# A change to a kernel

A Trainium2 kernel in Tile. Each change is traced through the code before it is run; then its result is given, and at the end why.

## The inputs

From the reference program:

~~~python
D_MODEL = 1024
BATCH = 1
SEQ = 1024
DEPTH = 1
HGRN_EXPAND = 128
HGRN_WIDTH = D_MODEL
HGRN_HEADS = HGRN_WIDTH // HGRN_EXPAND
HGRN_HEAD_V = HGRN_WIDTH // HGRN_HEADS
HGRN_CHUNK = 16
POOL_WINDOWS = (2, 4, 8, 16)
POOL_GROUPS = len(POOL_WINDOWS)
POOL_WIDTH = D_MODEL
POOL_GROUP_DIM = POOL_WIDTH // POOL_GROUPS
D_FF = 4 * D_MODEL
IN_COLS = 4 * HGRN_WIDTH + POOL_WIDTH + 2 * D_MODEL
DEEPNORM_ALPHA = (2.0 * DEPTH) ** 0.25
DEEPNORM_BETA = (8.0 * DEPTH) ** -0.25
LN_EPS = 1e-5
RMS_EPS = 1e-6
kernel_name = "hgrn2_multiscale_pool_gated_hybrid_deepnorm"
_drawn_inputs = setup_inputs
def setup_inputs(seed: int = 0) -> dict:
    key = jax.random.key(seed)
    ks = jax.random.split(key, 15)
    f32 = jnp.float32
    nrm = lambda k, s: jax.random.normal(k, s, f32)
    return {
        "x": nrm(ks[0], (BATCH, SEQ, D_MODEL)),
        "w_in": nrm(ks[1], (DEPTH, D_MODEL, IN_COLS)) * D_MODEL ** -0.5,
        "lb_logits": nrm(ks[2], (DEPTH + 1, HGRN_WIDTH)) * 0.5,
        "hgrn_norm_g": 1.0 + 0.05 * nrm(ks[3], (DEPTH, HGRN_WIDTH)),
        "w_a": nrm(ks[4], (DEPTH, HGRN_WIDTH, D_MODEL)) * HGRN_WIDTH ** -0.5,
        "w_pool": nrm(ks[5], (DEPTH, POOL_GROUPS, POOL_GROUP_DIM, POOL_GROUP_DIM)) * POOL_GROUP_DIM ** -0.5,
        "pool_scale": 1.0 + 0.05 * nrm(ks[6], (DEPTH, POOL_WIDTH)),
        "w_out": nrm(ks[7], (DEPTH, D_MODEL, D_MODEL)) * (D_MODEL ** -0.5) * DEEPNORM_BETA,
        "ln1_g": 1.0 + 0.05 * nrm(ks[8], (DEPTH, D_MODEL)),
        "ln1_b": 0.02 * nrm(ks[9], (DEPTH, D_MODEL)),
        "w_up": nrm(ks[10], (DEPTH, D_MODEL, D_FF)) * D_MODEL ** -0.5,
        "w_down": nrm(ks[11], (DEPTH, D_FF, D_MODEL)) * (D_FF ** -0.5) * DEEPNORM_BETA,
        "ln2_g": 1.0 + 0.05 * nrm(ks[12], (DEPTH, D_MODEL)),
        "ln2_b": 0.02 * nrm(ks[13], (DEPTH, D_MODEL)),
    }
def setup_inputs(seed=0):
    import zlib
    import numpy as np
    out = dict(_drawn_inputs(seed))
    spreads = {}
    factors = {'lb_logits': 6.24, 'hgrn_norm_g': 8.0, 'pool_scale': 4.593, 'ln1_b': 2.727, 'ln2_b': 2.755}
    for name, (base, spread) in spreads.items():
        noise = np.random.default_rng([zlib.crc32(name.encode()), seed]).standard_normal(out[name].shape)
        drawn = base * np.exp(spread * noise) if base else spread * noise
        out[name] = __import__('jax').numpy.asarray(drawn.astype(out[name].dtype))
    for name, factor in factors.items():
        out[name] = (out[name] * factor).astype(out[name].dtype)
    return out
~~~

## The kernel

This version passes the check below.

~~~python
import math
from contextlib import ExitStack, nullcontext
import concourse.bass as bass
import concourse.tile as tile
from concourse import mybir
from concourse.masks import make_identity
from concourse._compat import with_exitstack
F32 = mybir.dt.float32
F32R = mybir.dt.float32r
U32 = mybir.dt.uint32
AF = mybir.ActivationFunctionType
ALU = mybir.AluOpType
_TC = dict(schedule_with_timeline_sim=True)
P = 128
S = 1024
D = 1024
FF = 4096
KT = D // P
HEADS = 8
HALF = 512
CH = HALF // P
SUB = 16
NB = HALF // SUB
HALO = 16
WINDOWS = (2, 4, 8, 16)
ALPHA = 2.0 ** 0.25
LN_EPS = 1e-5
RMS_EPS = 1e-6
QSCALE = float(P) ** -0.5
PSUM = bass.MemoryType.PSUM
@with_exitstack
def tile_hybrid_block(
    ctx: ExitStack,
    tc: tile.TileContext,
    x: bass.AP,
    w_in: bass.AP,
    lb_logits: bass.AP,
    hgrn_norm_g: bass.AP,
    w_a: bass.AP,
    w_pool: bass.AP,
    pool_scale: bass.AP,
    w_out: bass.AP,
    ln1_g: bass.AP,
    ln1_b: bass.AP,
    w_up: bass.AP,
    w_down: bass.AP,
    ln2_g: bass.AP,
    ln2_b: bass.AP,
    out: bass.AP,
):
    nc = tc.nc
    V, A, G, PE = nc.vector, nc.scalar, nc.gpsimd, nc.tensor
    x2, out2 = x[0], out[0]
    w_in, w_a, w_out, w_up, w_down, w_pool = (
        t[0] for t in (w_in, w_a, w_out, w_up, w_down, w_pool)
    )
    const = ctx.enter_context(tc.tile_pool(name="const", bufs=1))
    act = ctx.enter_context(tc.tile_pool(name="act", bufs=42))
    wp = ctx.enter_context(tc.tile_pool(name="wp", bufs=3))
    rows = ctx.enter_context(tc.tile_pool(name="rows", bufs=8))
    pp = ctx.enter_context(tc.tile_pool(name="pp", bufs=4, space=PSUM))
    seq = [0]
    def nm(s):
        seq[0] += 1
        return f"{s}_{seq[0]}"
    def act_tile():
        return act.tile([P, HALF], F32R, tag="act", name=nm("act"))
    def ps_tile(tag="pj", bufs=4):
        return pp.tile([P, HALF], F32, tag=tag, name=nm("ps_" + tag), bufs=bufs)
    def f(t):
        return t.bitcast(F32)
    def load_weight(src, shape, pool=None, tag="", bufs=3, urgent=True):
        n = shape[0] * shape[1]
        pool = pool or wp
        with tc.high_priority() if urgent else nullcontext():
            raw = wp.tile([P, 1024], F32, tag="raw", name=nm("raw"), bufs=2)
            hi = pool.tile([P, 1024], F32R, tag=tag + "wh", name=nm("wh"), bufs=bufs)
            lo = pool.tile([P, 1024], F32R, tag=tag + "wl", name=nm("wl"), bufs=bufs)
            nc.sync.dma_start(out=raw[:, :n].rearrange("p (a b) -> p a b", b=shape[1]), in_=src)
            A.copy(hi[:, :n], raw[:, :n])
            V.tensor_sub(lo[:, :n], raw[:, :n], f(hi[:, :n]))
        return tuple(t[:, :n].rearrange("p (a b) -> p a b", b=shape[1]) for t in (hi, lo))
    def load_cols(src, c0, kt=KT, ncols=P, **kw):
        return load_weight(src[:, c0 : c0 + ncols].rearrange("(k p) c -> p k c", p=P), (kt, ncols), **kw)
    def load_rows(src, r0, **kw):
        return load_weight(src[r0 : r0 + P, :].rearrange("p (k c) -> p k c", c=HALF), (2, HALF), **kw)
    def mm3(ps, terms):
        n = len(terms)
        for i, (wh, wl, xh, xl) in enumerate(terms):
            PE.matmul(ps, wh, xh, start=i == 0, stop=False)
            PE.matmul(ps, wh, xl, start=False, stop=False)
            PE.matmul(ps, wl, xh, start=False, stop=i == n - 1)
    def split_act(src):
        hi, lo = act_tile(), act_tile()
        A.copy(hi, src)
        V.tensor_sub(lo, src, f(hi))
        return hi, lo
    ident = const.tile([P, P], F32, name="ident")
    make_identity(nc, ident)
    cmask = const.tile([P, P], F32, name="cmask")
    G.memset(cmask, 1.0)
    G.affine_select(
        out=cmask, in_=cmask, compare_op=ALU.is_ge, fill=0.0, base=0,
        pattern=[[1, P]], channel_multiplier=-1,
    )
    starts = const.tile([P, NB, SUB], F32, name="starts")
    G.memset(starts, 0.0)
    G.memset(starts[:, :, 0:1], 1.0)
    eps_rms = const.tile([P, 1], F32, name="eps_rms")
    G.memset(eps_rms, RMS_EPS)
    eps_ln = const.tile([P, 1], F32, name="eps_ln")
    G.memset(eps_ln, LN_EPS)
    inv_n = const.tile([P, HALO], F32, name="inv_n")
    for i in range(HALO):
        G.memset(inv_n[:, i : i + 1], 1.0 / (i + 1))
    att = [const.tile([P, CH, P], F32, name=f"att{i}") for i in range(2)]
    for t in att:
        G.memset(t, 0.0)
    xh = [[None] * KT for _ in range(2)]
    xl = [[None] * KT for _ in range(2)]
    def split_x(u, rt, th, tl, step=CH, banks=False):
        for k in range(KT):
            th[u][k], tl[u][k] = act_tile(), act_tile()
        for c0 in range(0, CH, step):
            w = slice(c0 * P, (c0 + step) * P)
            for k in range(KT):
                ps = ps_tile("hg" if k % 2 and banks else "tr", 2)
                for c in range(c0, c0 + step):
                    PE.transpose(ps[:, c * P : (c + 1) * P], rt[c][:, k * P : (k + 1) * P], ident)
                A.copy(th[u][k][:, w], ps[:, w])
                V.tensor_sub(tl[u][k][:, w], ps[:, w], f(th[u][k][:, w]))
    rt = []
    for t in range(8):
        rt.append(rows.tile([P, D], F32, tag="rows", name=nm("xr")))
        nc.sync.dma_start(out=rt[t], in_=x2[t * P : (t + 1) * P, :])
        if t == 0:
            early = {D: load_cols(w_in, D, urgent=False)}
    split_x(0, rt[:CH], xh, xl, 2, True)
    early[0] = load_cols(w_in, 0, urgent=False)
    split_x(1, rt[CH:], xh, xl, CH, True)
    prm_r = const.tile([32, P], F32, name="prm_r")
    nc.sync.dma_start(out=prm_r[0:16, :], in_=lb_logits.rearrange("l (j p) -> (l j) p", p=P))
    nc.sync.dma_start(out=prm_r[16:24, :], in_=hgrn_norm_g[0].rearrange("(j p) -> j p", p=P))
    nc.sync.dma_start(out=prm_r[24:32, :], in_=pool_scale[0].rearrange("(j p) -> j p", p=P))
    prm = const.tile([P, 32], F32, name="prm")
    ps = ps_tile("tr", 2)
    PE.transpose(ps[:, 0:32], prm_r, ident[0:32, 0:32])
    V.tensor_copy(prm, ps[:, 0:32])
    g_col, pscale = prm[:, 16:24], prm[:, 24:32]
    lb = const.tile([P, 8], F32, name="lb")
    one_lb = const.tile([P, 8], F32, name="one_lb")
    e01 = const.tile([P, 16], F32, name="e01")
    V.tensor_max(lb, prm[:, 0:8], prm[:, 8:16])
    V.tensor_sub(e01[:, 0:8], prm[:, 0:8], lb)
    V.tensor_sub(e01[:, 8:16], prm[:, 8:16], lb)
    A.activation(e01, e01, AF.Exp)
    V.tensor_add(lb, e01[:, 0:8], e01[:, 8:16])
    V.reciprocal(lb, lb)
    V.tensor_mul(lb, lb, e01[:, 0:8])
    V.tensor_scalar(one_lb, lb, -1.0, 1.0, ALU.mult, ALU.add)
    with tc.tile_pool(name="tmp", bufs=1) as tmp:
        def tt(tag, bufs=1):
            return tmp.tile([P, HALF], F32, tag=tag, name=nm(tag), bufs=bufs)
        def tw(tag, bufs=1):
            return tmp.tile([P, HALO + HALF], F32, tag=tag, name=nm(tag), bufs=bufs)
        def small(tag, shape, bufs=2):
            return tmp.tile(shape, F32, tag=tag, name=nm(tag), bufs=bufs)
        def project(c0, evac):
            wh, wl = early[c0] if c0 in early else load_cols(w_in, c0)
            for u in range(2):
                ps = ps_tile()
                n = HALF // 2 if c0 == D and u == 0 else HALF
                for w in (slice(i, i + n) for i in range(0, HALF, n)):
                    mm3(ps[:, w], [(wh[:, k], wl[:, k], xh[u][k][:, w], xl[u][k][:, w]) for k in range(KT)])
                with tc.high_priority():
                    evac(u, ps)
        def head_inputs(h):
            fs, qs, og = [], [], []
            def ev_f(u, ps):
                t = tw("sig", 4)[:, :HALF]
                A.activation(t, ps, AF.Sigmoid)
                V.tensor_scalar(t, t, one_lb[:, h : h + 1], lb[:, h : h + 1], ALU.mult, ALU.add)
                fs.append(t)
            def ev_q(u, ps):
                t = tt("q", 3)
                A.activation(t, ps, AF.Sigmoid)
                V.scalar_tensor_tensor(t, ps, QSCALE, t, ALU.mult, ALU.mult)
                qs.append(t)
            def ev_og(u, ps):
                t = tt("og", 3)
                A.activation(t, ps, AF.Sigmoid)
                og.append(t)
            project(1 * D + h * P, ev_f)
            project(0 * D + h * P, ev_q)
            project(3 * D + h * P, ev_og)
            return fs, qs, og
        def pair_values(h):
            ws = [
                load_weight(
                    w_in[k4 * P : (k4 + 4) * P, 2 * D + h * P : 2 * D + (h + 2) * P].rearrange("(k p) c -> p k c", p=P),
                    (4, 2 * P),
                )
                for k4 in (0, 4)
            ]
            vs = []
            for u in range(2):
                v = tmp.tile([P, CH, 2, P], F32, tag="v", name=nm("v"), bufs=3)
                vs.append(v)
                for c2 in range(0, CH, 2):
                    ps = ps_tile()
                    for c in range(2):
                        w = slice((c2 + c) * P, (c2 + c + 1) * P)
                        mm3(ps[:, c * 2 * P : (c + 1) * 2 * P], [
                            (xh[u][k][:, w], xl[u][k][:, w], *(wt[:, k % 4] for wt in ws[k // 4])) for k in range(KT)
                        ])
                    with tc.high_priority():
                        A.copy(v[:, c2 : c2 + 2].rearrange("p c h d -> p (c h d)"), ps)
            return vs
        def blk(t):
            return t.rearrange("p (b s) -> p b s", s=SUB)
        def pair(t):
            return t.rearrange("p (b e s) -> p b e s", e=2, s=SUB)
        def half64(t, e):
            return t.rearrange("p (c e b s) -> p c e b s", e=2, b=2, s=2 * SUB)[:, :, e]
        def bc(a, shape):
            return a.unsqueeze(len(a.shape)).to_broadcast(shape)
        def hgrn(h, u, ft, q, v, og, state):
            fd = tt("tA")
            V.tensor_tensor_scan(fd, starts.rearrange("p b s -> p (b s)"), ft, 1.0, ALU.max, ALU.mult)
            V.tensor_scalar(ft, ft, -1.0, 1.0, ALU.mult, ALU.add)
            k = ft
            r = tt("tC")
            V.reciprocal(r, fd)
            T = small("T", [P, NB])
            G.tensor_copy(T, blk(fd)[:, :, SUB - 1])
            T2 = T.rearrange("p (b e) -> p b e", e=2)
            p32 = small("p32", [P, CH, 4])
            p32f = p32.rearrange("p c b -> p (c b)")
            G.tensor_mul(p32f, T2[:, :, 0], T2[:, :, 1])
            p64 = small("p64", [P, CH, 2])
            p32p = p32f.rearrange("p (b e) -> p b e", e=2)
            G.tensor_mul(p64.rearrange("p c e -> p (c e)"), p32p[:, :, 0], p32p[:, :, 1])
            dec = small("dec", [P, CH])
            G.tensor_mul(dec, p64[:, :, 0], p64[:, :, 1])
            eq = small("eq", [P, CH, 4])
            G.memset(eq[:, :, 0:1], 1.0)
            G.tensor_copy(eq[:, :, 1], p32[:, :, 0])
            G.tensor_copy(eq[:, :, 2], p64[:, :, 0])
            G.tensor_mul(eq[:, :, 3], p64[:, :, 0], p32[:, :, 2])
            ek = small("ek", [P, CH, 4])
            G.memset(ek[:, :, 3:4], 1.0)
            G.tensor_copy(ek[:, :, 2], p32[:, :, 3])
            G.tensor_copy(ek[:, :, 1], p64[:, :, 1])
            G.tensor_mul(ek[:, :, 0], p64[:, :, 1], p32[:, :, 1])
            V.tensor_mul(q, q, fd)
            kc = tt("tD")
            V.tensor_mul(kc, k, r)
            kr = tt("tE")
            V.tensor_mul(blk(kr), blk(kc), bc(T, [P, NB, SUB]))
            V.tensor_copy(pair(kc)[:, :, 0], pair(kr)[:, :, 0])
            qc = tt("tF")
            V.tensor_copy(pair(qc)[:, :, 1], pair(q)[:, :, 1])
            V.tensor_mul(
                pair(qc)[:, :, 0], pair(q)[:, :, 0],
                bc(pair(r)[:, :, 0, SUB - 1], [P, NB // 2, SUB]),
            )
            V.tensor_mul(pair(q)[:, :, 1], pair(q)[:, :, 1], bc(T2[:, :, 0], [P, NB // 2, SUB]))
            V.tensor_mul(pair(kr)[:, :, 0], pair(kr)[:, :, 0], bc(T2[:, :, 1], [P, NB // 2, SUB]))
            q64 = tmp.tile([P, CH, 2, 32], F32, tag="q64", name=nm("q64"))
            k64 = tmp.tile([P, CH, 2, 32], F32, tag="k64", name=nm("k64"))
            V.tensor_copy(q64[:, :, 0], half64(q, 1)[:, :, 0])
            V.tensor_mul(q64[:, :, 1], half64(q, 1)[:, :, 1], bc(p32[:, :, 2], [P, CH, 32]))
            V.tensor_copy(k64[:, :, 1], half64(kr, 0)[:, :, 1])
            V.tensor_mul(k64[:, :, 0], half64(kr, 0)[:, :, 0], bc(p32[:, :, 1], [P, CH, 32]))
            qi = tt("tA")
            b32 = lambda t: t.rearrange("p (b s) -> p b s", s=32)
            V.tensor_mul(b32(qi), b32(q), bc(eq.rearrange("p c b -> p (c b)"), [P, 16, 32]))
            ke = tt("tC")
            V.tensor_mul(b32(ke), b32(kr), bc(ek.rearrange("p c b -> p (c b)"), [P, 16, 32]))
            pt = ps_tile("tr", 2)
            for c in range(CH):
                PE.transpose(pt[:, c * P : (c + 1) * P], ke[:, c * P : (c + 1) * P], ident)
            ket = tt("tH")
            A.copy(ket, pt)
            ds = ps_tile("hg", 2)
            for c in range(CH):
                PE.matmul(ds[:, c * P : (c + 1) * P], ket[:, c * P : (c + 1) * P], v[:, c, h % 2], start=True, stop=True)
            st = tt("st", 2)
            for c in range(CH):
                o = st[:, c * P : (c + 1) * P]
                if state is None and c == 0:
                    V.tensor_copy(o, ds[:, 0:P])
                else:
                    prev = state[:, 3 * P :] if c == 0 else st[:, (c - 1) * P : c * P]
                    V.scalar_tensor_tensor(o, prev, dec[:, c : c + 1], ds[:, c * P : (c + 1) * P], ALU.mult, ALU.add)
            sc = ps_tile("hg", 2)
            for c in range(CH):
                w = slice(c * P, (c + 1) * P)
                PE.matmul(sc[:, w], kc[:, w], qc[:, w], start=True, stop=True)
            for c in range(CH):
                PE.matmul(
                    sc[0:64, c * P + 64 : (c + 1) * P],
                    k64[:, c].rearrange("p a b -> p (a b)"),
                    q64[:, c].rearrange("p a b -> p (a b)"),
                    start=True, stop=True,
                )
            for c in range(CH):
                for b in (0, 2):
                    lo = c * P + b * 32
                    PE.matmul(
                        sc[b * 32 : b * 32 + 32, lo + 32 : lo + 64],
                        kr[:, lo : lo + 32], q[:, lo + 32 : lo + 64], start=True, stop=True,
                    )
            at = att[(2 * h + u) % 2]
            V.copy_predicated(
                at, cmask.bitcast(U32).unsqueeze(1).to_broadcast([P, CH, P]),
                sc.rearrange("p (c t) -> p c t", t=P),
            )
            o = ps_tile("hg", 2)
            for c in range(CH):
                w = slice(c * P, (c + 1) * P)
                first = state is None and c == 0
                PE.matmul(o[:, w], at[:, c], v[:, c, h % 2], start=True, stop=first)
                if not first:
                    prev = state[:, 3 * P :] if c == 0 else st[:, (c - 1) * P : c * P]
                    PE.matmul(o[:, w], qi[:, w], prev, start=False, stop=True)
            ss = small("ss", [P, CH])
            on = tt("tH")
            for c in range(CH):
                w = slice(c * P, (c + 1) * P)
                A.activation(on[:, w], o[:, w], AF.Square, accum_out=ss[:, c : c + 1])
            A.activation(ss, ss, AF.Sqrt, bias=eps_rms, scale=1.0 / P)
            V.reciprocal(ss, ss)
            for c in range(CH):
                w = slice(c * P, (c + 1) * P)
                A.activation(on[:, w], o[:, w], AF.Copy, scale=ss[:, c : c + 1])
            pt = ps_tile("tr", 2)
            for c in range(CH):
                PE.transpose(pt[:, c * P : (c + 1) * P], on[:, c * P : (c + 1) * P], ident)
            V.scalar_tensor_tensor(og, pt, g_col[:, h : h + 1], og, ALU.mult, ALU.mult)
            return st, split_act(og)
        m = [None] * 8
        def apply_w_a(hp, parts):
            ws = [load_rows(w_a, (hp + i) * P) for i in range(2)]
            for j in range(8):
                if m[j] is None:
                    m[j] = rows.tile([P, S], F32, tag="rows", name=nm("m"))
            for u in range(2):
                for j in range(8):
                    ps = ps_tile()
                    mm3(ps, [
                        (*(w[:, j // CH, j % CH * P : (j % CH + 1) * P] for w in ws[i]), *parts[hp + i][u])
                        for i in range(2)
                    ])
                    mu = m[j][:, u * HALF : (u + 1) * HALF]
                    if hp == 0:
                        A.copy(mu, ps)
                    else:
                        V.tensor_add(mu, mu, ps)
        nxt = head_inputs(0)
        vs_nxt = pair_values(0)
        parts = {}
        for h in range(HEADS):
            fs, qs, og = nxt
            if h % 2 == 0:
                vs = vs_nxt
            state, parts[h] = None, []
            for u in range(2):
                state, hl = hgrn(h, u, fs[u], qs[u], vs[u], og[u], state)
                parts[h].append(hl)
            if h + 1 < HEADS:
                nxt = head_inputs(h + 1)
                if h % 2:
                    vs_nxt = pair_values(h + 1)
            if h >= 2 and h % 2 == 0:
                apply_w_a(h - 2, parts)
        def pool_inputs(g):
            pv = [[None, None], [None, None]]
            for i in range(2):
                def ev_pv(u, ps):
                    t = tw("sig", 4)
                    if u == 0:
                        G.memset(t[:, 0:HALO], 0.0)
                    else:
                        G.tensor_copy(t[:, 0:HALO], pv[i][0][:, HALF:])
                    A.copy(t[:, HALO:], ps)
                    pv[i][u] = t
                project(4 * D + (2 * g + i) * P, ev_pv)
            return pv
        pv = pool_inputs(0)
        apply_w_a(6, parts)
        merged = [[None] * KT for _ in range(2)]
        for g, win in enumerate(WINDOWS):
            if g:
                pv = pool_inputs(g)
            pl = [[None, None], [None, None]]
            for u in range(2):
                for i in range(2):
                    cur = pv[i][u]
                    for lev in range(g + 1):
                        s = 1 << lev
                        nx = tw("tA" if lev % 2 == 0 else "tC")
                        lo = 2 * s - 1
                        V.tensor_add(nx[:, lo:], cur[:, lo:], cur[:, lo - s : HALO + HALF - s])
                        cur = nx
                    pd = tt("tD")
                    V.scalar_tensor_tensor(pd, cur[:, HALO:], 1.0 / win, pv[i][u][:, HALO:], ALU.mult, ALU.subtract)
                    if u == 0:
                        V.tensor_mul(pd[:, : win - 1], cur[:, HALO : HALO + win - 1], inv_n[:, : win - 1])
                        V.tensor_sub(pd[:, : win - 1], pd[:, : win - 1], pv[i][u][:, HALO : HALO + win - 1])
                    hl = tmp.tile([P, 2, HALF], F32R, tag="v", name=nm("pl"), bufs=3)
                    hi, lo = hl[:, 0], hl[:, 1]
                    A.copy(hi, pd)
                    V.tensor_sub(lo, pd, f(hi))
                    pl[u][i] = (hi, lo)
            wph, wpl = load_cols(w_pool[g], 0, kt=2, ncols=256)
            for i in range(2):
                j = 2 * g + i
                gb = [None, None]
                def ev_gb(u, ps):
                    gb[u] = tt("og", 3)
                    A.activation(gb[u], ps, AF.Sigmoid)
                def ev_ga(u, ps):
                    t = tt("tE")
                    A.activation(t, ps, AF.Sigmoid)
                    mu = m[j][:, u * HALF : (u + 1) * HALF]
                    V.tensor_mul(mu, mu, t)
                project(6 * D + j * P, ev_gb)
                project(5 * D + j * P, ev_ga)
                for u in range(2):
                    ps = ps_tile()
                    mm3(ps, [
                        (wph[:, c, i * P : (i + 1) * P], wpl[:, c, i * P : (i + 1) * P], *pl[u][c])
                        for c in range(2)
                    ])
                    V.scalar_tensor_tensor(gb[u], ps, pscale[:, j : j + 1], gb[u], ALU.mult, ALU.mult)
                    mu = m[j][:, u * HALF : (u + 1) * HALF]
                    V.tensor_add(mu, mu, gb[u])
                    merged[u][j] = split_act(mu)
    with tc.tile_pool(name="mlp", bufs=1) as mp:
        lng = {}
        for name, src in (("g1", ln1_g), ("b1", ln1_b), ("g2", ln2_g), ("b2", ln2_b)):
            lng[name] = mp.tile([P, D], F32, tag="ln_" + name[0], name="ln_" + name)
            nc.scalar.dma_start(out=lng[name], in_=src.to_broadcast([P, D]))
        def stats(t, cc, st):
            V.bn_stats(st[:, cc], t[:, cc * HALF : (cc + 1) * HALF])
        def layer_norm(t, st, gk, bk, fast=False):
            mv = mp.tile([P, 4], F32, tag="lmv", name=nm("lmv"), bufs=4)
            mean, rstd = mv[:, 0:1], mv[:, 2:3]
            V.bn_aggr(mv[:, 0:2], st)
            A.activation(rstd, mv[:, 1:2], AF.Sqrt, bias=eps_ln)
            halves = [slice(i * HALF, (i + 1) * HALF) for i in range(2)]
            if fast:
                for w in halves:
                    V.scalar_tensor_tensor(t[:, w], t[:, w], mean, lng[gk][:, w], ALU.subtract, ALU.mult)
                V.reciprocal(rstd, rstd)
                for w in halves:
                    V.scalar_tensor_tensor(t[:, w], t[:, w], rstd, lng[bk][:, w], ALU.mult, ALU.add)
                return
            V.reciprocal(rstd, rstd)
            V.tensor_scalar(mv[:, 3:4], mean, rstd, -1.0, ALU.mult, ALU.mult)
            A.activation(t, t, AF.Identity, bias=mv[:, 3:4], scale=rstd)
            V.tensor_mul(t, t, lng[gk])
            G.tensor_add(t, t, lng[bk])
        def stat_tile():
            return mp.tile([P, 2, 6], F32, tag="lst", name=nm("lst"), bufs=8)
        moving = dict(pool=mp, tag="m", bufs=4)
        r = [None] * 8
        st1 = [None] * 8
        x1h = [[None] * KT for _ in range(2)]
        x1l = [[None] * KT for _ in range(2)]
        for cc in range(2):
            wo = []
            for k2 in range(0, KT, 2):
                hi, lo = load_weight(
                    w_out[k2 * P : (k2 + 2) * P, cc * HALF : (cc + 1) * HALF].rearrange("(k p) c -> p k c", p=P),
                    (2, HALF), **({} if cc == 0 and k2 < 6 else moving),
                )
                for k in range(2):
                    wo.append((hi[:, k], lo[:, k]))
            for t in range(8):
                u, c = divmod(t, CH)
                if cc == 0:
                    r[t] = rows.tile([P, D], F32, tag="rows", name=nm("r"))
                    st1[t] = stat_tile()
                    nc.sync.dma_start(out=r[t], in_=x2[t * P : (t + 1) * P, :])
                ps = ps_tile()
                w = slice(c * P, (c + 1) * P)
                mm3(ps, [(merged[u][k][0][:, w], merged[u][k][1][:, w], *wo[k]) for k in range(KT)])
                rc = r[t][:, cc * HALF : (cc + 1) * HALF]
                V.scalar_tensor_tensor(rc, rc, ALPHA, ps, ALU.mult, ALU.add)
                stats(r[t], cc, st1[t])
                if cc == 1:
                    layer_norm(r[t], st1[t], "g1", "b1", c >= CH - 2)
                    if c == CH - 1:
                        split_x(u, r[u * CH : t + 1], x1h, x1l)
        def up(ws, u):
            hs = []
            for wh, wl in ws:
                ps = ps_tile()
                mm3(ps, [(wh[:, k], wl[:, k], x1h[u][k], x1l[u][k]) for k in range(KT)])
                with tc.high_priority():
                    rl = mp.tile([P, HALF], F32, tag="rl", name=nm("rl"), bufs=3)
                    A.activation(rl, ps, AF.Relu)
                    V.tensor_mul(rl, rl, rl)
                    hs.append(split_act(rl))
            return hs
        def down(hs, wd, u, first, last):
            for c in range(CH):
                t = u * CH + c
                w = slice(c * P, (c + 1) * P)
                st = stat_tile() if last else None
                for cc in range(2):
                    ps = ps_tile("hg" if cc else "pj", 2 if cc else 4)
                    mm3(ps, [
                        (hh[:, w], hl[:, w], wh[:, cc], wl[:, cc])
                        for (hh, hl), (wh, wl) in zip(hs, wd)
                    ])
                    y = r[t][:, cc * HALF : (cc + 1) * HALF]
                    if first:
                        V.scalar_tensor_tensor(y, y, ALPHA, ps, ALU.mult, ALU.add)
                    else:
                        V.tensor_add(y, y, ps)
                    if last:
                        stats(r[t], cc, st)
                if last:
                    layer_norm(r[t], st, "g2", "b2", t == 7)
                    for i, q in enumerate((nc.sync, nc.scalar) if t == 7 else (nc.sync,)):
                        w = slice(i * HALF, (i + 1) * HALF if t == 7 else D)
                        q.dma_start(out=out2[t * P : (t + 1) * P, w], in_=r[t][:, w])
        NF = 2
        blocks = [range(i, i + NF) for i in range(0, FF // P, NF)]
        for fb in blocks[:-2]:
            ws = [load_cols(w_up, i * P) for i in fb]
            hs = [up(ws, u) for u in range(2)]
            wd = [load_rows(w_down, i * P, **moving) for i in fb]
            for u in range(2):
                down(hs[u], wd, u, fb[0] == 0, False)
        ws = [load_cols(w_up, i * P) for i in blocks[-2]]
        hs = [up(ws, u) for u in range(2)]
        ws = [load_cols(w_up, i * P) for i in blocks[-1]]
        wd = [
            load_rows(w_down, i * P, **moving)
            for b in blocks[-2:] for i in b
        ]
        for u in range(2):
            hs[u] += up(ws, u)
            down(hs[u], wd, u, False, True)
_INS = [
    "x", "w_in", "lb_logits", "hgrn_norm_g", "w_a", "w_pool", "pool_scale", "w_out",
    "ln1_g", "ln1_b", "w_up", "w_down", "ln2_g", "ln2_b",
]
_OUTS = [((1, 1024, 1024), "float32")]
def kernel(**inputs):
    import numpy as _np
    import concourse.bacc as _bacc
    import concourse.tile as _tile
    from concourse import mybir as _mybir
    from concourse.bass_utils import run_bass_kernel_spmd as _run
    nc = _bacc.Bacc("TRN2", target_bir_lowering=False, num_devices=1)
    arrays, args = {}, []
    for name in _INS:
        a = _np.ascontiguousarray(inputs[name])
        arrays[f"in_{name}_dram"] = a
        args.append(nc.dram_tensor(f"in_{name}_dram", a.shape, _mybir.dt.from_np(a.dtype), kind="ExternalInput").ap())
    for i, (shape, dtype) in enumerate(_OUTS):
        dt = _mybir.dt.from_np(_np.dtype(dtype))
        args.append(nc.dram_tensor(f"out_{i}_dram", shape, dt, kind="ExternalOutput").ap())
    with _tile.TileContext(nc, **_TC) as tc:
        tile_hybrid_block(tc, *args)
    r = _run(nc, [arrays], core_ids=[0])
    got = tuple(r.results[0][f"out_{i}_dram"] for i in range(len(_OUTS)))
    return got[0]
~~~

## The check

Each version is built for the chip and then run in the instruction-level simulator with its race detector on. The run must end, and the outputs must be finite and agree with the reference within bounds. A version can fail by a data race, a semaphore race, a deadlock, NaN or inf, wrong values, a read of memory that it has not written, or a refusal by the build. The simulator fills memory that was never written with NaN and refuses most reads of bytes that still belong to an earlier tile. Tile gives a tile its slot at its first write; tiles of one tag take their slots in the order in which the code first writes them, while other ready work may be reordered; a deadlock over slots is found when the kernel is built.

## Change 1, to the kernel above

~~~diff
--- before.py
+++ after.py
@@ -55,10 +55,14 @@
         t[0] for t in (w_in, w_a, w_out, w_up, w_down, w_pool)
     )
     const = ctx.enter_context(tc.tile_pool(name="const", bufs=1))
-    act = ctx.enter_context(tc.tile_pool(name="act", bufs=42))
-    wp = ctx.enter_context(tc.tile_pool(name="wp", bufs=3))
     rows = ctx.enter_context(tc.tile_pool(name="rows", bufs=8))
     pp = ctx.enter_context(tc.tile_pool(name="pp", bufs=4, space=PSUM))
+    hd = ctx.enter_context(tc.tile_pool(name="hd", bufs=1, space=bass.MemoryType.DRAM))
+    stat = ctx.enter_context(tc.tile_pool(name="stat", bufs=1))
+    act_scope = ExitStack()
+    act = act_scope.enter_context(tc.tile_pool(name="act", bufs=42))
+    w_scope = ExitStack()
+    wp = w_scope.enter_context(tc.tile_pool(name="wp", bufs=3, side="right"))
     seq = [0]
     def nm(s):
         seq[0] += 1
@@ -103,9 +107,6 @@
         out=cmask, in_=cmask, compare_op=ALU.is_ge, fill=0.0, base=0,
         pattern=[[1, P]], channel_multiplier=-1,
     )
-    starts = const.tile([P, NB, SUB], F32, name="starts")
-    G.memset(starts, 0.0)
-    G.memset(starts[:, :, 0:1], 1.0)
     eps_rms = const.tile([P, 1], F32, name="eps_rms")
     G.memset(eps_rms, RMS_EPS)
     eps_ln = const.tile([P, 1], F32, name="eps_ln")
@@ -113,9 +114,6 @@
     inv_n = const.tile([P, HALO], F32, name="inv_n")
     for i in range(HALO):
         G.memset(inv_n[:, i : i + 1], 1.0 / (i + 1))
-    att = [const.tile([P, CH, P], F32, name=f"att{i}") for i in range(2)]
-    for t in att:
-        G.memset(t, 0.0)
     xh = [[None] * KT for _ in range(2)]
     xl = [[None] * KT for _ in range(2)]
     def split_x(u, rt, th, tl, step=CH, banks=False):
@@ -158,7 +156,13 @@
     V.reciprocal(lb, lb)
     V.tensor_mul(lb, lb, e01[:, 0:8])
     V.tensor_scalar(one_lb, lb, -1.0, 1.0, ALU.mult, ALU.add)
-    with tc.tile_pool(name="tmp", bufs=1) as tmp:
+    with tc.tile_pool(name="tmp", bufs=1, side="right") as tmp:
+        starts = tmp.tile([P, NB, SUB], F32, name="starts")
+        G.memset(starts, 0.0)
+        G.memset(starts[:, :, 0:1], 1.0)
+        att = [tmp.tile([P, CH, P], F32, name=f"att{i}") for i in range(2)]
+        for t in att:
+            G.memset(t, 0.0)
         def tt(tag, bufs=1):
             return tmp.tile([P, HALF], F32, tag=tag, name=nm(tag), bufs=bufs)
         def tw(tag, bufs=1):
@@ -437,38 +441,60 @@
                     mu = m[j][:, u * HALF : (u + 1) * HALF]
                     V.tensor_add(mu, mu, gb[u])
                     merged[u][j] = split_act(mu)
-    with tc.tile_pool(name="mlp", bufs=1) as mp:
-        lng = {}
-        for name, src in (("g1", ln1_g), ("b1", ln1_b), ("g2", ln2_g), ("b2", ln2_b)):
-            lng[name] = mp.tile([P, D], F32, tag="ln_" + name[0], name="ln_" + name)
-            nc.scalar.dma_start(out=lng[name], in_=src.to_broadcast([P, D]))
-        def stats(t, cc, st):
-            V.bn_stats(st[:, cc], t[:, cc * HALF : (cc + 1) * HALF])
-        def layer_norm(t, st, gk, bk, fast=False):
-            mv = mp.tile([P, 4], F32, tag="lmv", name=nm("lmv"), bufs=4)
-            mean, rstd = mv[:, 0:1], mv[:, 2:3]
-            V.bn_aggr(mv[:, 0:2], st)
-            A.activation(rstd, mv[:, 1:2], AF.Sqrt, bias=eps_ln)
-            halves = [slice(i * HALF, (i + 1) * HALF) for i in range(2)]
-            if fast:
-                for w in halves:
-                    V.scalar_tensor_tensor(t[:, w], t[:, w], mean, lng[gk][:, w], ALU.subtract, ALU.mult)
-                V.reciprocal(rstd, rstd)
-                for w in halves:
-                    V.scalar_tensor_tensor(t[:, w], t[:, w], rstd, lng[bk][:, w], ALU.mult, ALU.add)
-                return
+    def stats(t, cc, st):
+        V.bn_stats(st[:, cc], t[:, cc * HALF : (cc + 1) * HALF])
+    def layer_norm(t, st, gamma, beta, fast=False):
+        mv = stat.tile([P, 4], F32, tag="lmv", name=nm("lmv"), bufs=4)
+        mean, rstd = mv[:, 0:1], mv[:, 2:3]
+        V.bn_aggr(mv[:, 0:2], st)
+        A.activation(rstd, mv[:, 1:2], AF.Sqrt, bias=eps_ln)
+        halves = [slice(i * HALF, (i + 1) * HALF) for i in range(2)]
+        if fast:
+            for w in halves:
+                V.scalar_tensor_tensor(t[:, w], t[:, w], mean, gamma[:, w], ALU.subtract, ALU.mult)
             V.reciprocal(rstd, rstd)
-            V.tensor_scalar(mv[:, 3:4], mean, rstd, -1.0, ALU.mult, ALU.mult)
-            A.activation(t, t, AF.Identity, bias=mv[:, 3:4], scale=rstd)
-            V.tensor_mul(t, t, lng[gk])
-            G.tensor_add(t, t, lng[bk])
-        def stat_tile():
-            return mp.tile([P, 2, 6], F32, tag="lst", name=nm("lst"), bufs=8)
+            for w in halves:
+                V.scalar_tensor_tensor(t[:, w], t[:, w], rstd, beta[:, w], ALU.mult, ALU.add)
+            return
+        V.reciprocal(rstd, rstd)
+        V.tensor_scalar(mv[:, 3:4], mean, rstd, -1.0, ALU.mult, ALU.mult)
+        A.activation(t, t, AF.Identity, bias=mv[:, 3:4], scale=rstd)
+        V.tensor_mul(t, t, gamma)
+        G.tensor_add(t, t, beta)
+    def stat_tile():
+        return stat.tile([P, 2, 6], F32, tag="lst", name=nm("lst"), bufs=8)
+    def ln_params(pool, **srcs):
+        out = []
+        for name, src in srcs.items():
+            out.append(pool.tile([P, D], F32, tag="ln_" + name, name="ln_" + name))
+            nc.scalar.dma_start(out=out[-1], in_=src.to_broadcast([P, D]))
+        return out
+    NP = FF // P // 2
+    hid = [[hd.tile([P, HALF], F32, tag=f"h{i}_{s}", name=f"h{i}_{s}") for s in range(7)] for i in range(NP)]
+    r = [None] * 8
+    xc = {name: [None] * CH for name in ("a11", "a12", "a22", "s1", "s2", "s3", "s4")}
+    xf = {name: [None] * CH for name in ("a11", "a12")}
+    def split(src, tile_of):
+        hi, lo = tile_of(), tile_of()
+        A.copy(hi, src)
+        V.tensor_sub(lo, src, f(hi))
+        return hi, lo
+    def transposed(u, k):
+        ps = ps_tile("tr", 2)
+        for c in range(CH):
+            PE.transpose(ps[:, c * P : (c + 1) * P], r[u * CH + c][:, k * P : (k + 1) * P], ident)
+        return ps
+    def first_tokens():
+        for k in range(KT):
+            name, kp = ("a11", "a12")[k // CH], k % CH
+            ps = transposed(0, k)
+            xc[name][kp] = split(ps, act_tile)
+            xf[name][kp] = f(act_tile())
+            A.copy(xf[name][kp], ps)
+    with tc.tile_pool(name="wo", bufs=1, side="right", reuse_waits="tile") as mp:
+        g1, b1 = ln_params(mp, g1=ln1_g, b1=ln1_b)
         moving = dict(pool=mp, tag="m", bufs=4)
-        r = [None] * 8
         st1 = [None] * 8
-        x1h = [[None] * KT for _ in range(2)]
-        x1l = [[None] * KT for _ in range(2)]
         for cc in range(2):
             wo = []
             for k2 in range(0, KT, 2):
@@ -491,61 +517,185 @@
                 V.scalar_tensor_tensor(rc, rc, ALPHA, ps, ALU.mult, ALU.add)
                 stats(r[t], cc, st1[t])
                 if cc == 1:
-                    layer_norm(r[t], st1[t], "g1", "b1", c >= CH - 2)
-                    if c == CH - 1:
-                        split_x(u, r[u * CH : t + 1], x1h, x1l)
-        def up(ws, u):
-            hs = []
-            for wh, wl in ws:
-                ps = ps_tile()
-                mm3(ps, [(wh[:, k], wl[:, k], x1h[u][k], x1l[u][k]) for k in range(KT)])
-                with tc.high_priority():
-                    rl = mp.tile([P, HALF], F32, tag="rl", name=nm("rl"), bufs=3)
-                    A.activation(rl, ps, AF.Relu)
-                    V.tensor_mul(rl, rl, rl)
-                    hs.append(split_act(rl))
-            return hs
-        def down(hs, wd, u, first, last):
-            for c in range(CH):
-                t = u * CH + c
-                w = slice(c * P, (c + 1) * P)
-                st = stat_tile() if last else None
-                for cc in range(2):
-                    ps = ps_tile("hg" if cc else "pj", 2 if cc else 4)
-                    mm3(ps, [
-                        (hh[:, w], hl[:, w], wh[:, cc], wl[:, cc])
-                        for (hh, hl), (wh, wl) in zip(hs, wd)
-                    ])
-                    y = r[t][:, cc * HALF : (cc + 1) * HALF]
-                    if first:
-                        V.scalar_tensor_tensor(y, y, ALPHA, ps, ALU.mult, ALU.add)
-                    else:
-                        V.tensor_add(y, y, ps)
-                    if last:
-                        stats(r[t], cc, st)
-                if last:
-                    layer_norm(r[t], st, "g2", "b2", t == 7)
-                    for i, q in enumerate((nc.sync, nc.scalar) if t == 7 else (nc.sync,)):
-                        w = slice(i * HALF, (i + 1) * HALF if t == 7 else D)
-                        q.dma_start(out=out2[t * P : (t + 1) * P, w], in_=r[t][:, w])
-        NF = 2
-        blocks = [range(i, i + NF) for i in range(0, FF // P, NF)]
-        for fb in blocks[:-2]:
-            ws = [load_cols(w_up, i * P) for i in fb]
-            hs = [up(ws, u) for u in range(2)]
-            wd = [load_rows(w_down, i * P, **moving) for i in fb]
-            for u in range(2):
-                down(hs[u], wd, u, fb[0] == 0, False)
-        ws = [load_cols(w_up, i * P) for i in blocks[-2]]
-        hs = [up(ws, u) for u in range(2)]
-        ws = [load_cols(w_up, i * P) for i in blocks[-1]]
-        wd = [
-            load_rows(w_down, i * P, **moving)
-            for b in blocks[-2:] for i in b
-        ]
-        for u in range(2):
-            hs[u] += up(ws, u)
-            down(hs[u], wd, u, False, True)
+                    layer_norm(r[t], st1[t], g1, b1, c >= CH - 2)
+                    if t == CH - 1:
+                        first_tokens()
+    w_scope.close()
+    with tc.tile_pool(name="up", bufs=1, side="right", reuse_waits="tile") as up:
+        def c_tile():
+            return up.tile([P, HALF], F32, tag="c", name=nm("c"), bufs=8)
+        n_x = [0]
+        def x_tile():
+            n_x[0] += 1
+            return act_tile() if n_x[0] > 15 else up.tile([P, HALF], F32R, tag="x", name=nm("x"), bufs=15)
+        def second_tokens():
+            s1 = []
+            for kp in range(CH):
+                ps = transposed(1, kp)
+                a21 = c_tile()
+                A.copy(a21, ps)
+                ps = transposed(1, kp + CH)
+                xc["a22"][kp] = split(ps, x_tile)
+                s1.append(f(act_tile()))
+                V.tensor_add(s1[kp], a21, ps)
+                V.tensor_sub(a21, xf["a11"][kp], a21)
+                xc["s3"][kp] = split(a21, x_tile)
+                s2 = xf["a11"][kp]
+                V.tensor_sub(s2, s1[kp], s2)
+                xc["s2"][kp] = split(s2, act_tile)
+                V.tensor_sub(xf["a12"][kp], xf["a12"][kp], s2)
+            for kp in range(CH):
+                xc["s1"][kp] = split(s1[kp], act_tile)
+            for kp in range(CH):
+                xc["s4"][kp] = split(xf["a12"][kp], act_tile)
+        def w_raw(i):
+            raw = []
+            for kh in range(2):
+                t = up.tile([P, CH, 2, P], F32, tag="raw", name=nm("raw"), bufs=2)
+                nc.sync.dma_start(
+                    out=t.rearrange("p k n c -> p k (n c)"),
+                    in_=w_up[kh * HALF : (kh + 1) * HALF, i * 2 * P : (i + 1) * 2 * P].rearrange("(k p) c -> p k c", p=P),
+                )
+                raw += [t[:, :, 0], t[:, :, 1]]
+            return raw
+        def w_part(src):
+            return split(src, lambda: up.tile([P, CH, P], F32R, tag="w", name=nm("w"), bufs=14))
+        def w_diff(a, b):
+            t = up.tile([P, CH, P], F32, tag="t", name=nm("t"), bufs=3)
+            V.tensor_sub(t, a, b)
+            return t
+        def prod(ps, w, name, first):
+            wh, wl = w
+            for k, (th, tl) in enumerate(xc[name]):
+                PE.matmul(ps, wh[:, k], th, start=first and k == 0, stop=False, skip_group_check=True)
+                PE.matmul(ps, wh[:, k], tl, start=False, stop=False, skip_group_check=True)
+                PE.matmul(ps, wl[:, k], th, start=False, stop=k == CH - 1, skip_group_check=True)
+        def copied(ps):
+            t = c_tile()
+            A.copy(t, ps)
+            return t
+        def added(a, ps):
+            V.tensor_add(a, a, ps)
+            return a
+        def relu2(t, src):
+            A.activation(t, src, AF.Relu)
+            A.activation(t, t, AF.Square)
+            return t
+        for i in range(NP):
+            b11, b12, b21, b22 = w_raw(i)
+            pa, pc, pz = ps_tile(), ps_tile(), ps_tile("hg", 2)
+            prod(pa, w_part(b11), "a11", True)
+            c11 = copied(pa)
+            prod(pc, w_part(b21), "a12", True)
+            if i == 0:
+                second_tokens()
+            t1 = w_diff(b12, b11)
+            t2 = w_diff(b22, t1)
+            prod(pa, w_part(t2), "s2", False)
+            h11 = relu2(added(c11, pc), c11)
+            c21 = copied(pa)
+            prod(pz, w_part(w_diff(b22, b12)), "s3", True)
+            c22 = copied(pz)
+            prod(pa, w_part(t1), "s1", False)
+            V.tensor_sub(t2, b21, t2)
+            prod(pz, w_part(t2), "a22", False)
+            h22 = relu2(added(c22, pa), c22)
+            prod(pa, w_part(b22), "s4", False)
+            h21 = relu2(added(c21, pz), c21)
+            h12 = relu2(c_tile(), pa)
+            def put(slot, t):
+                nc.sync.dma_start(out=hid[i][slot], in_=t)
+            s1 = c_tile()
+            V.tensor_add(s1, h21, h22)
+            put(4, s1)
+            put(3, h22)
+            V.tensor_sub(h21, h11, h21)
+            put(5, h21)
+            put(0, h11)
+            s2 = c_tile()
+            V.tensor_sub(s2, s1, h11)
+            put(2, s2)
+            s4 = c_tile()
+            V.tensor_sub(s4, h12, s2)
+            put(1, h12)
+            put(6, s4)
+    act_scope.close()
+    M = 4
+    with tc.tile_pool(name="dn", bufs=1, reuse_waits="tile") as dn:
+        g2, b2 = ln_params(dn, g2=ln2_g, b2=ln2_b)
+        def d_tile(tag, bufs, dt=F32):
+            return dn.tile([P, 2, HALF], dt, tag=tag, name=nm(tag), bufs=bufs)
+        def d_split(src, tag):
+            return split(src, lambda: d_tile(tag, 8, F32R))
+        def d_diff(a, b):
+            t = d_tile("dt", 4)
+            V.tensor_sub(t, a, b)
+            return t
+        touched = set()
+        def add_to(t, n, ps):
+            y = r[t][:, n * HALF : (n + 1) * HALF]
+            if (t, n) not in touched:
+                V.scalar_tensor_tensor(y, y, ALPHA, ps, ALU.mult, ALU.add)
+                touched.add((t, n))
+            else:
+                V.tensor_add(y, y, ps)
+        steps = (
+            ("p1", 0, 1, True, (0, 0)), ("p2", 1, 0, True, (0, 0)), ("p6", 2, 1, False, (1, 0)),
+            ("p7", 5, 0, True, (1, 1)), ("p5", 4, 1, False, (1, 1)), ("p4", 3, 0, False, (1, 0)),
+            ("p3", 6, 1, False, (0, 1)),
+        )
+        NBLK = NP // M
+        for b in range(NBLK):
+            banks = [
+                [ps_tile() for _ in range(CH)],
+                [ps_tile(tag, 2) for tag in ("hg", "hg", "tr", "tr")],
+            ]
+            if b % 2:
+                banks.reverse()
+            ws = []
+            for g in range(2):
+                raw = dn.tile([P, 4, D], F32, tag="draw", name=nm("draw"), bufs=3)
+                r0 = (b * M + g * 2) * 2 * P
+                nc.sync.dma_start(out=raw, in_=w_down[r0 : r0 + 4 * P, :].rearrange("(k p) c -> p k c", p=P))
+                v = raw.rearrange("p (g s) (n c) -> p g s n c", s=2, n=2)
+                ws.append([v[:, :, s, n] for s in range(2) for n in range(2)])
+            t1, t2 = [None] * 2, [None] * 2
+            for name, slot, chain, fresh, (u, nh) in steps:
+                ops = []
+                for g in range(2):
+                    hf = d_tile("hf", 3)
+                    for p in range(2):
+                        nc.sync.dma_start(out=hf[:, p], in_=hid[b * M + g * 2 + p][slot])
+                    hp = d_split(hf, "dh")
+                    b11, b12, b21, b22 = ws[g]
+                    if name == "p6":
+                        t1[g] = d_diff(b12, b11)
+                        t2[g] = d_diff(b22, t1[g])
+                    elif name == "p4":
+                        V.tensor_sub(t2[g], b21, t2[g])
+                    src = dict(p1=b11, p2=b21, p6=t2[g], p5=t1[g], p4=t2[g], p3=b22).get(name)
+                    if name == "p7":
+                        src = d_diff(b22, b12)
+                    ops.append((*hp, *d_split(src, "dw")))
+                last = b == NBLK - 1
+                for c in range(CH):
+                    ps = banks[1 - chain][c]
+                    w = slice(c * P, (c + 1) * P)
+                    for n in range(M):
+                        hh, hl, wh, wl = (t[:, n % 2] for t in ops[n // 2])
+                        PE.matmul(ps, hh[:, w], wh, start=fresh and n == 0, stop=False, skip_group_check=True)
+                        PE.matmul(ps, hh[:, w], wl, start=False, stop=False, skip_group_check=True)
+                        PE.matmul(ps, hl[:, w], wh, start=False, stop=n == M - 1, skip_group_check=True)
+                    t = u * CH + c
+                    add_to(t, nh, ps)
+                    if last and name in ("p4", "p3"):
+                        st = stat_tile()
+                        for cc in range(2):
+                            stats(r[t], cc, st)
+                        layer_norm(r[t], st, g2, b2, t == CH - 1)
+                        for q, eng in enumerate((nc.sync, nc.scalar) if t == CH - 1 else (nc.sync,)):
+                            w = slice(q * HALF, (q + 1) * HALF if t == CH - 1 else D)
+                            eng.dma_start(out=out2[t * P : (t + 1) * P, w], in_=r[t][:, w])
 _INS = [
     "x", "w_in", "lb_logits", "hgrn_norm_g", "w_a", "w_pool", "pool_scale", "w_out",
     "ln1_g", "ln1_b", "w_up", "w_down", "ln2_g", "ln2_b",
~~~

### Trace

**Step 1. The diff, hunk by hunk.**
- Pools: `act` moves to `act_scope` and `wp` to `w_scope` with `side="right"`. New are `hd` (DRAM) and `stat` (SBUF).
- `starts` and `att` move from `const` to `tmp`, and `tmp` goes to the right side.
- `layer_norm` and `stat_tile` now draw from `stat`. `ln_params`, `hid` (16 × 7 DRAM tiles [128, 512]), `xc`, `xf`, `split`, `transposed` and `first_tokens` are new.
- The output projection runs in pool `wo` (`ln_*`, `mwh`, `mwl`).
- The up projection becomes a seven-product scheme in pool `up`: tags `c` 8, `x` 15, `raw` 2, `w` 14, `t` 3; PSUM tags `pj`, `hg`, `tr`.
- The down projection becomes seven products per block in pool `dn`: tags `hf` 3, `dh` 8, `dw` 8, `dt` 4, `draw` 3, with all eight PSUM banks in use.

**Step 2. Does SBUF still fit in the tmp phase?** Rounded to 32 bytes, per partition:
- `const`: 512+512+32+32+64+512+128+32+32+64 = 1920.
- `rows` 32768, `act` 86016, `wp` 8·4096 = 32768.
- `stat`: 4·32 + 8·64 = 640.
- `tmp`: `sig` 8448, `q` 6144, `og` 6144, `v` 12288, `tA`/`tC` 4224, `tD`/`tE`/`tF`/`tH` 8192, `st` 4096, `q64`/`k64` 2048, small tiles 832, `starts` and `att` 6144, in sum 58560.

The total is 212672. The Trainium skill's SBUF size table leaves about 208 KiB, which is 212992. That fits by a few hundred bytes at most; any further reservation is not printed.

**Step 3. Do the later phases fit?** In `up`: 16384+30720+8192+28672+6144 = 90112. With 1920+32768+640+86016 = 121344 this makes 211456, below 212992. In `dn`: 8192 (`ln_*`) + 32768 + 32768 + 16384 + 12288 + 49152 = 151552, plus 35328 for `const`, `rows` and `stat`, gives 186880. Right-side pools close in stack order: `tmp`, `wo`, then `w_scope.close()`. `act_scope.close()` comes after `up` has closed.

**Step 4. Moved reads.** `starts` and `att` are written by `G.memset` at the top of the `tmp` block, before `hgrn` reads them. `eps_ln` stays in `const`. Nothing calls `load_weight` after `w_scope.close()`.

**Step 5. Can `act` run out?** `merged` holds 32 slots. At `t == 3`, `cc == 1`, merged[0] has had its last matmul, so 16 + 10 = 26 slots can be had for the 24 tiles of `first_tokens`. In `second_tokens` the tag starts at 24. The loop adds 4 (`s1`), 8 (`s2` splits) and 1 (the 16th `x_tile`), and frees the 4 `xf["a11"]` tiles: 33. The `s1` splits bring 8 and free 4: 37. The `s4` splits peak at 40 + 2 = 42 on the last one, exactly `bufs=42`, since `xf["a12"][3]` is freed only after its split. It fits.

**Step 6. The other `up` tags.** `c`: c11 is live, four `a21` tiles pass through, then c21, c22, h12, s1, s2, s4 make 7 live of 8. `t`: t1, t2 and the difference for "s3" are 3 of 3, and `prod(pz, w_part(w_diff(b22, b12)), ...)` frees the third without needing another. `w`: 7 pairs per trip, each freed by its own product. `raw`: two per trip. Each closes for trips 0, 7 and 15 alike.

**Step 7. Is the algebra of the up part right?** pa = P1, then +P6, +P5, +P3. pz = P7, then `V.tensor_sub(t2, b21, t2)` makes −T4, so pz = P7−P4. h11 = P1+P2; h22 = P7+(P1+P6+P5); h21 = (P1+P6)+(P7−P4); h12 = P1+P6+P5+P3. All four blocks match the Winograd form.

**Step 8. Does accumulating after a read hold?** Only `first and k == 0` starts a group, and it covers a bank of its own. The Trainium skill's PSUM page says reads by VectorE or ScalarE do not change the written bits, so later `start=False` matmuls add. Reads and following writes of a bank are ordered by Tile's tracked dependences.

**Step 9. Down shapes and signs.** `raw` is [128, 4, 1024]; the views `v[:, :, s, n]` are [128, 2, 512], matching `d_tile`. Row r0 = (b·4+2g)·256 matches the 256 hidden columns of each `i`. Slots 0 to 6 hold h11, h12, S2, h22, S1, S3, S4, and the steps pair them rightly with b11, b21, T2, −T4, T1, T3, b22. The bank sums added into `r` give all four blocks.

**Step 10. The `dt` slots, block b = 0 by hand.** Tiles come from `d_diff`, that is `d_tile("dt", 4)`.
- Steps p1 and p2 use none.
- Step p6, g = 0: `t1[0]` takes slot 0 and `t2[0]` slot 1. For g = 1: `t1[1]` slot 2, `t2[1]` slot 3. All four are taken.
- Step p7, g = 0: `src = d_diff(b22, b12)` asks for a fifth.

Which of the four is free? `t1[g]` is read again by `p5=t1[g]`, and p5 follows p7 in `steps`. `t2[g]` is rewritten by `V.tensor_sub(t2[g], b21, t2[g])` and read again in p4, later still. None can be released before p7's request.

**Step 11. Could reordering let p5 go first?** The last read of `t1[0]` is p5's `d_split(src, "dw")`: `A.copy` into the hi tile and a subtract into the lo tile, both of tag `dw`. Tiles of one tag are first written in code order, so p5's `dw` tiles come after p7's. The `dw` tiles of p7 are written from the fifth `dt` tile. The chain is: fifth `dt` waits for `t1` or `t2` to be released; `t1` waits for p5's `dw` writes; those wait for p7's `dw` writes; those wait for the fifth `dt`. For `t2` the same holds through p4's splits. The circle closes with no path through another tag, whatever the priorities. Free slots in `dw` do not help, nor does `reuse_waits="tile"`, whose effect is not printed but whose name suggests waits on reuse rather than more slots.

**Step 12. The remaining `dn` tags.** `hf` 3 is released by each split. `dh` and `dw` need 4 per step of 8. `draw` has two live of 3. PSUM: `pj` 4, `hg` 2 and `tr` 2 supply the eight banks, one set per block. None of these blocks.

**Step 13. Weighing.** The narrow space margin is only a possible refusal. The `dt` circle is certain on every schedule: five live tiles in four slots at the first block's p7. The build should find it while allocating slots, before any value is computed. The forecast is a deadlock.

Verdict before the run: it deadlocks (chance of passing: 4 in 100).

### Result

The version deadlocked.

~~~text
DeadlockException: Deadlock detected!
Tile draw_1805_10889 (needed by I-10890, InstDMACopy from kernel.py::659) is waiting for a slot of tag 'draw' of pool 'dn' (bufs=3); all of that tag's slots are held by draw_1718_10343, draw_1719_10345, draw_1804_10887.
Tile dt_1757_10584 (needed by I-10585, InstTensorTensor from kernel.py::632) is waiting for a slot of tag 'dt' of pool 'dn' (bufs=4); all of that tag's slots are held by dt_1743_10502, dt_1744_10504, dt_1750_10517, dt_1751_10519.
Tile dh_1777_10732 (needed by I-10734, InstTensorCopy from kernel.py::479) is waiting for a slot of tag 'dh' of pool 'dn' (bufs=8); all of that tag's slots are held by dh_1755_10580, dh_1756_10581, dh_1761_10593, dh_1762_10594, dh_1767_10658, dh_1768_10659, dh_1772_10669, dh_1773_10670.
Tile hf_1791_10816 (needed by I-10817, InstDMACopy from kernel.py::668) is waiting for a slot of tag 'hf' of pool 'dn' (bufs=3); all of that tag's slots are held by hf_1776_10729, hf_1781_10741, hf_1786_10805.
If the tiles on a line above must be live at the same time, raise bufs= for their tag or give some of them another tag.
  line 719, in kernel: with _tile.TileContext(nc, **_TC) as tc:
~~~

## Trying a fix

Steps 10 and 11 found this: dt_1757_10584 is the `d_diff(b22, b12)` of p7 for g = 0, and dt_1743, dt_1744, dt_1750 and dt_1751 are t1 and t2 of both groups. The draw, dh and hf lines queue behind it. A repair supplies a fifth `dt` slot.

~~~diff
--- before.py
+++ after.py
@@ -629,5 +629,5 @@
             return split(src, lambda: d_tile(tag, 8, F32R))
         def d_diff(a, b):
-            t = d_tile("dt", 4)
+            t = d_tile("dt", 5)
             V.tensor_sub(t, a, b)
             return t
~~~

With five slots the first difference of p7 gets a slot and is released by its own split, so the second can reuse it; t1 is then released in p5 and t2 in p4. The `dn` phase grows by 4096 bytes to 190976, below the 211456 of `up`. The other tags are released by earlier steps. What remains is a race or wrong values that the stopped build could not show; the algebra recounts correctly. Chance of passing: 88 in 100.

The patched version passed the check.

The run confirms that five `dt` slots let the build order every instruction, and that races and values pass too; the patched version was not run on a chip. This cures the fault and keeps the whole change. It costs 4096 bytes per partition in `dn`. The second difference of "p7" has to reuse the slot of the first, so those two cannot overlap freely. The printed code shows no second place that needs mending.

## Why change 1 failed

The rule that decides the case is the check's own statement: tiles of one tag are first written in the order in which the code writes them. The release of `t1` and `t2` depends on `dw` tiles that come after those of "p7", so no priority can bring it forward.

Before the change nothing protected these lines, because the down projection formed no differences and had no `dt` tag. Its weights went straight from `load_rows` into the matmuls.

On a chip. The build stops while the instructions are being ordered, so no program exists and nothing reaches a chip.

The trace in hindsight. Steps 10 and 11 hold, and they decided the verdict. The recounts agree: 212672 bytes in the `tmp` phase, 211456 in `up`, 186880 in `dn`, and a peak of 42 `act` slots. The pass of the patched version settles the narrow margin of step 2, because the repair changes only `dn`, which then sums to 190976. It also supports steps 5 to 9, whose lines it keeps. Step 11 added a guess about `reuse_waits="tile"`, whose effect is not printed; the fifth slot alone was enough, with that argument left in place.

To carry over. When a rewrite keeps temporaries of one tag across several steps, count those still to be read when the next one is requested. Check too whether their last reads write a tag whose earlier tiles depend on that request.
